# Attention back half: phase-scoped SBUF and PSUM pools, row-split probability transposes into a four-bank PSUM tile, and values matmuls run in two halves

A Trainium2 kernel in Tile, reviewed for correctness before it was run.

## The reference

~~~python
import jax, jax.numpy as jnp
from jax import lax
import numpy as np
D_MODEL = 1024
BATCH = 1
SEQ = 1024
DEPTH = 2
N_META = 16
D_MIX = 1024
FOURIER_HEADS = 4
FOURIER_HEAD_DIM = 64
D_FOURIER = FOURIER_HEADS * FOURIER_HEAD_DIM
POOL_WINDOWS = (2, 4, 8, 16)
N_POOL_GROUPS = 4
POOL_GROUP_DIM = 64
D_POOL = N_POOL_GROUPS * POOL_GROUP_DIM
MLA_HEADS = 4
QK_NOPE_DIM = 128
QK_ROPE_DIM = 64
V_HEAD_DIM = 128
D_ATTN = MLA_HEADS * V_HEAD_DIM
Q_LORA_RANK = 384
KV_LORA_RANK = 256
ROPE_THETA = 10000.0
QUERY_BLOCK = 128
NORM_EPS = 1e-6
IN_SIZES = (D_FOURIER, D_FOURIER, D_POOL, D_POOL, Q_LORA_RANK, KV_LORA_RANK, QK_ROPE_DIM, D_ATTN)
D_IN = 2 * D_FOURIER + 2 * D_POOL + Q_LORA_RANK + KV_LORA_RANK + QK_ROPE_DIM + D_ATTN
kernel_name = "hymba_fnet_pool_mla_encoder"
def rms_norm(x, w):
    xf = x.astype(jnp.float32)
    y = xf * lax.rsqrt(jnp.mean(xf * xf, axis=-1, keepdims=True) + NORM_EPS)
    return (y * w.astype(jnp.float32)).astype(x.dtype)
def rope_tables(length):
    inv = 1.0 / (ROPE_THETA ** (jnp.arange(0, QK_ROPE_DIM, 2, dtype=jnp.float32) / QK_ROPE_DIM))
    ang = jnp.arange(length, dtype=jnp.float32)[:, None] * inv[None, :]
    return jnp.cos(ang), jnp.sin(ang)
def apply_rope(t, cos, sin):
    tf = t.astype(jnp.float32)
    half = QK_ROPE_DIM // 2
    t1, t2 = tf[..., :half], tf[..., half:]
    out = jnp.concatenate([t1 * cos - t2 * sin, t2 * cos + t1 * sin], axis=-1)
    return out.astype(t.dtype)
def fourier_mix(f_in, fourier_w):
    B, L, _ = f_in.shape
    xf = f_in.reshape(B, L, FOURIER_HEADS, FOURIER_HEAD_DIM).astype(jnp.float32)
    y = jnp.fft.fft2(xf, axes=(1, 3), norm="ortho").real.astype(f_in.dtype)
    y = jnp.einsum('blhc,hcd->blhd', y, fourier_w)
    return y.reshape(B, L, D_FOURIER)
def pool_mix(p_in, pool_w, pool_scale):
    B, L, _ = p_in.shape
    xg = p_in.reshape(B, L, N_POOL_GROUPS, POOL_GROUP_DIM).astype(jnp.float32)
    cs = jnp.concatenate([jnp.zeros((B, 1, N_POOL_GROUPS, POOL_GROUP_DIM), jnp.float32),
                          jnp.cumsum(xg, axis=1)], axis=1)
    idx = jnp.arange(L)
    outs = []
    for g, w in enumerate(POOL_WINDOWS):
        lo = jnp.clip(idx - w // 2, 0, L)
        hi = jnp.clip(idx + w // 2, 0, L)
        s = cs[:, hi, g] - cs[:, lo, g]
        cnt = (hi - lo).astype(jnp.float32)[None, :, None]
        outs.append(s / cnt - xg[:, :, g])
    y = jnp.stack(outs, axis=2).astype(p_in.dtype)
    y = jnp.einsum('blgc,gcd->blgd', y, pool_w).reshape(B, L, D_POOL)
    return y * pool_scale
def mla_mix(c_q, c_kv, k_r, q_norm_w, w_uq, kv_norm_w, w_ukv, cos, sin):
    B, L, _ = c_q.shape
    dq = QK_NOPE_DIM + QK_ROPE_DIM
    q = (rms_norm(c_q, q_norm_w) @ w_uq).reshape(B, L, MLA_HEADS, dq)
    q = jnp.concatenate([q[..., :QK_NOPE_DIM],
                         apply_rope(q[..., QK_NOPE_DIM:], cos[None, :, None], sin[None, :, None])], axis=-1)
    kv = (rms_norm(c_kv, kv_norm_w) @ w_ukv).reshape(B, L, MLA_HEADS, QK_NOPE_DIM + V_HEAD_DIM)
    k_nope, v = kv[..., :QK_NOPE_DIM], kv[..., QK_NOPE_DIM:]
    k_rope = apply_rope(k_r, cos[None], sin[None])
    k = jnp.concatenate([k_nope, jnp.broadcast_to(k_rope[:, :, None, :], (B, L, MLA_HEADS, QK_ROPE_DIM))], axis=-1)
    scale = dq ** -0.5
    def attend(qb):
        s = jnp.einsum('bqhd,bkhd->bhqk', qb, k).astype(jnp.float32) * scale
        p = jax.nn.softmax(s, axis=-1).astype(v.dtype)
        return jnp.einsum('bhqk,bkhd->bqhd', p, v)
    o_meta = attend(q[:, :N_META])
    n_blk = (L - N_META) // QUERY_BLOCK
    qb = jnp.moveaxis(q[:, N_META:].reshape(B, n_blk, QUERY_BLOCK, MLA_HEADS, dq), 1, 0)
    o = lax.map(attend, qb)
    o = jnp.moveaxis(o, 0, 1).reshape(B, L - N_META, MLA_HEADS, V_HEAD_DIM)
    return jnp.concatenate([o_meta, o], axis=1).reshape(B, L, D_ATTN)
def setup_inputs(seed: int = 0) -> dict:
    key = jax.random.key(seed)
    ks = jax.random.split(key, 13)
    f32 = jnp.float32
    nrm = lambda k, shape, fan: jax.random.normal(k, shape, f32) * (fan ** -0.5)
    return {
        "x": jax.random.normal(ks[0], (BATCH, SEQ, D_MODEL), f32),
        "meta_tokens": jax.random.normal(ks[1], (N_META, D_MODEL), f32),
        "norm_w": 1.0 + 0.02 * jax.random.normal(ks[2], (DEPTH, D_MODEL), f32),
        "w_in": nrm(ks[3], (DEPTH, D_MODEL, D_IN), D_MODEL),
        "fourier_w": nrm(ks[4], (DEPTH, FOURIER_HEADS, FOURIER_HEAD_DIM, FOURIER_HEAD_DIM), FOURIER_HEAD_DIM),
        "pool_w": nrm(ks[5], (DEPTH, N_POOL_GROUPS, POOL_GROUP_DIM, POOL_GROUP_DIM), POOL_GROUP_DIM),
        "pool_scale": 1.0 + 0.02 * jax.random.normal(ks[6], (DEPTH, D_POOL), f32),
        "q_norm_w": 1.0 + 0.02 * jax.random.normal(ks[7], (DEPTH, Q_LORA_RANK), f32),
        "w_uq": nrm(ks[8], (DEPTH, Q_LORA_RANK, MLA_HEADS * (QK_NOPE_DIM + QK_ROPE_DIM)), Q_LORA_RANK),
        "kv_norm_w": 1.0 + 0.02 * jax.random.normal(ks[9], (DEPTH, KV_LORA_RANK), f32),
        "w_ukv": nrm(ks[10], (DEPTH, KV_LORA_RANK, MLA_HEADS * (QK_NOPE_DIM + V_HEAD_DIM)), KV_LORA_RANK),
        "w_out": nrm(ks[11], (DEPTH, D_MIX, D_MODEL), D_MIX),
        "final_norm_w": 1.0 + 0.02 * jax.random.normal(ks[12], (D_MODEL,), f32),
    }
def reference(x, meta_tokens, norm_w, w_in, fourier_w, pool_w, pool_scale, q_norm_w, w_uq,
              kv_norm_w, w_ukv, w_out, final_norm_w):
    B = x.shape[0]
    h = jnp.concatenate([jnp.broadcast_to(meta_tokens[None].astype(x.dtype), (B, N_META, D_MODEL)), x], axis=1)
    L = h.shape[1]
    cos, sin = rope_tables(L)
    split_idx = np.cumsum(IN_SIZES)[:-1].tolist()
    for l in range(DEPTH):
        u = rms_norm(h, norm_w[l]) @ w_in[l]
        f_in, f_gate, p_in, p_gate, c_q, c_kv, k_r, a_gate = jnp.split(u, split_idx, axis=-1)
        y_f = fourier_mix(f_in, fourier_w[l])
        y_p = pool_mix(p_in, pool_w[l], pool_scale[l])
        y_a = mla_mix(c_q, c_kv, k_r, q_norm_w[l], w_uq[l], kv_norm_w[l], w_ukv[l], cos, sin)
        mix = jnp.concatenate([y_f * jax.nn.silu(f_gate),
                               y_p * jax.nn.silu(p_gate),
                               y_a * jax.nn.silu(a_gate)], axis=-1)
        h = h + mix @ w_out[l]
    return rms_norm(h, final_norm_w)[:, N_META:]
_drawn_inputs = setup_inputs
def setup_inputs(seed=0):
    import zlib
    import numpy as np
    out = dict(_drawn_inputs(seed))
    spreads = {}
    factors = {'norm_w': 4.224,
     'pool_scale': 7.785,
     'q_norm_w': 8.0,
     'kv_norm_w': 8.0,
     'final_norm_w': 2.888}
    for name, (base, spread) in spreads.items():
        noise = np.random.default_rng([zlib.crc32(name.encode()), seed]).standard_normal(out[name].shape)
        drawn = base * np.exp(spread * noise) if base else spread * noise
        out[name] = __import__('jax').numpy.asarray(drawn.astype(out[name].dtype))
    for name, factor in factors.items():
        out[name] = (out[name] * factor).astype(out[name].dtype)
    return out
~~~

## The kernel before

This version passed the check below.

Parts that the change does not touch are left out, as marked.

~~~python
import math
from contextlib import ExitStack
import concourse.bass as bass
import concourse.tile as tile
from concourse import mybir
from concourse.masks import make_identity
from concourse._compat import with_exitstack
F32 = mybir.dt.float32
F32R = mybir.dt.float32r
AF = mybir.ActivationFunctionType
ALU = mybir.AluOpType
AX = mybir.AxisListType
P = 128
L = 1040
META = 16
DEPTH = 2
D = 1024
KC = D // P
HEADS = 4
EPS = 1e-6
SCALE = 192.0 ** -0.5
NF = 262
COL = dict(f=0, fg=256, p=512, pg=768, cq=1024, ckv=1408, kr=1664, ag=1728)
FULL = [(0, 348), (348, 348), (696, 344)]
REAL = [(0, 512), (512, 512)]
V_NORM, V_PS, V_Q, V_KV, V_FIN = 0, 16, 20, 26, 30
NVEC = 38
def fp(ap):
    return ap.bitcast(F32)
@with_exitstack
def hymba_encoder(ctx: ExitStack, tc: tile.TileContext, ht, win, wkr, vecs, fw, pw, wuq, wuk, wuv,
                  wout, cos_t, sin_t, dft_t, feat_t, fix_t, out):
    nc = tc.nc
    ctr = [0]
    def nm(s):
        ctr[0] += 1
        return f"{s}_{ctr[0]}"
    const = ctx.enter_context(tc.tile_pool(name="const", bufs=1))
    sl_pool = ctx.enter_context(tc.tile_pool(name="slabs", bufs=NSLAB))
    w_pool = ctx.enter_context(tc.tile_pool(name="weights", bufs=7))
    k2_pool = ctx.enter_context(tc.tile_pool(name="mid", bufs=NMID))
    sm_pool = ctx.enter_context(tc.tile_pool(name="small", bufs=4))
    psum = ctx.enter_context(tc.tile_pool(name="psum", bufs=6, space=bass.MemoryType.PSUM))
    dram = ctx.enter_context(tc.tile_pool(name="scratch", bufs=1, space=bass.MemoryType.DRAM))
    def slab(name, dt=F32, shape=(P, 1056)):
        return sl_pool.tile(list(shape), dt, tag="slab", name=nm(name))
    def mid(name, shape, dt=F32R):
        return k2_pool.tile(list(shape), dt, tag="mid", name=nm(name))
    def small(name, shape, bufs=4):
        return sm_pool.tile(list(shape), F32, tag=name, name=nm(name), bufs=bufs)
    def bank(tag="mm"):
        return psum.tile([P, 512], F32, tag=tag, name=nm(tag), bufs=NMM if tag == "mm" else 8 - NMM)
    def mm(o, a, b, first, last):
        nc.tensor.matmul(o, a, b, start=first, stop=last)
    def mm3(o, wh, wl, xh, xl, first, last):
        mm(o, wh, xh, first, False)
        mm(o, wh, xl, False, False)
        mm(o, wl, xh, False, last)
    def hilo(hi, lo, src):
        nc.scalar.copy(hi, src)
        nc.vector.tensor_tensor(lo, src, fp(hi), ALU.subtract)
    wide = const.tile([P, 512], F32R, name="ones")
    nc.vector.memset(fp(wide), 1.0)
    ones = wide[:, 0:P]
    warm = bank("t")
    for _ in range(NWARM):
        mm(warm, ones, wide, True, True)
    del warm
    ident = const.tile([P, P], F32, name="ident")
    make_identity(nc, ident)
    vec = const.tile([P, NVEC], F32, name="vec")
    fix = const.tile([P, 2, 16], F32, name="fix")
    turn = const.tile([P, 2], F32, name="turn")
    iv = ident[:, 0:96].rearrange("p (a t c) -> p t a c", a=3, t=2)
    def col(base, i):
        return vec[:, base + i:base + i + 1]
    jobs = []
    for l in range(DEPTH):
        for name in ("ckv", "kr", "p", "pg", "f", "fg", "ag", "cq"):
            if name == "kr":
                for hf in range(2):
                    jobs.append(("kr", wkr[l, :, 4 * hf:4 * hf + 4, :], 4, 64))
                continue
            halves = [(t, hf) for t in range({"ag": 4, "cq": 3}.get(name, 2)) for hf in range(2)]
            if l == 0 and name == "ckv":
                halves = [(0, 0), (1, 0), (0, 1), (1, 1)]
            for t, hf in halves:
# ... lines 88 to 102 left out
    def w_load(upto):
        while pos[0] < min(upto, len(jobs)):
            kind, src, k, m = jobs[pos[0]]
            t = w_pool.tile([P, k, m], F32, tag="raw", name=nm("wraw"), bufs=3)
# ... lines 107 to 109 left out
    def w_split(upto):
        while pos[1] < min(upto, len(jobs)):
            i = pos[1]
            kind, src, k, m = jobs[i]
            r = raw.pop(i)
            if kind == "kr":
                t = w_pool.tile([P, k, 2 * m], F32R, tag="whl", name=nm("whl"))
                hilo(t[:, :, 0:m], t[:, :, m:2 * m], r)
                split[i] = (t, None)
            elif kind == "pair":
                t = slab("wp", F32R, (P, 2, k, m))
                hilo(t[:, 0], t[:, 1], r)
                split[i] = (t[:, 0], t[:, 1])
            else:
                hi = w_pool.tile([P, k, m], F32R, tag="whl", name=nm("whi"))
                lo = w_pool.tile([P, k, m], F32R, tag="whl", name=nm("wlo"))
                hilo(hi, lo, r)
                split[i] = (hi, lo)
            pos[1] += 1
    def w_get():
        i = pos[2]
        ahead = i + 1
        while ahead < min(i + 3, len(jobs)) and jobs[ahead][0] != "pair":
            ahead += 1
        w_load(ahead)
        w_split(ahead)
        w_load(ahead + 2)
        pos[2] += 1
        return split.pop(i)
    def inv_rms(ssq, n, count, eps_row=None, alloc=None, mul=1.0, more=()):
        alloc = alloc or slab
        v, y, t = alloc("v"), alloc("y"), alloc("nt")
        if n > 512:
            sh, sl = alloc("sh", F32R), alloc("sl", F32R)
            hilo(sh[:, :n], sl[:, :n], ssq[:, :n])
        for c0, m in (FULL if n == L else REAL if n == L - META else [(0, n)]):
            b = bank("t")
            if n > 512:
                mm(b[:, :m], ones, sh[:, c0:c0 + m], True, False)
                mm(b[:, :m], ones, sl[:, c0:c0 + m], False, True)
            else:
                parts = [ssq] + list(more)
                for i, q in enumerate(parts):
                    mm(b[:, :m], fp(ones), q[:, c0:c0 + m], i == 0, i == len(parts) - 1)
            if eps_row is None:
                nc.vector.tensor_scalar(v[:, c0:c0 + m], b[:, :m], 1.0 / count, EPS, ALU.mult, ALU.add)
            else:
                nc.vector.scalar_tensor_tensor(v[:, c0:c0 + m], b[:, :m], 1.0 / count, eps_row[:, c0:c0 + m],
                                               ALU.mult, ALU.add)
        nc.scalar.activation(y[:, :n], v[:, :n], AF.Abs_reciprocal_sqrt)
        nc.scalar.activation(t[:, :n], y[:, :n], AF.Square)
        nc.vector.scalar_tensor_tensor(t[:, :n], t[:, :n], -0.5 * mul, v[:, :n], ALU.mult, ALU.mult)
        nc.vector.scalar_tensor_tensor(y[:, :n], t[:, :n], 1.5 * mul, y[:, :n], ALU.add, ALU.mult)
        return v, y
    def add_square(acc, x, n):
        q = slab("sq")
        nc.scalar.activation(q[:, :n], x[:, :n], AF.Square)
        if acc is None:
            return q
        nc.vector.tensor_tensor(acc[:, :n], acc[:, :n], q[:, :n], ALU.add)
        return acc
    def norm_in(l, k, hh, hl, h):
        w = col(V_NORM, 8 * l + k)
        nc.scalar.activation(hh, h, AF.Copy, scale=w)
        nc.vector.scalar_tensor_tensor(hl, h, w, fp(hh), ALU.mult, ALU.subtract)
    h1_d = dram.tile([KC, P, L], F32, name="h1_d")
    part_d = [dram.tile([KC, P, L], F32, name=f"part_d{l}") for l in range(DEPTH)]
    gate_d = [dram.tile([HEADS, P, L], F32, name=f"gate_d{l}") for l in range(DEPTH)]
# ... lines 178 to 180 left out
    for i in range(2):
        kind, src, k, m = jobs[i]
        first.append((src, w_pool.tile([P, k, m], F32, tag="raw", name=nm("wraw"), bufs=3),
                      w_pool.tile([P, k, m], F32R, tag="whl", name=nm("whi")),
                      w_pool.tile([P, k, m], F32R, tag="whl", name=nm("wlo"))))
    def first_load(i, ks):
        src, r, hi, lo = first[i]
        nc.sync.dma_start(r[:, ks], src[:, ks])
    def first_split(i, ks):
        src, r, hi, lo = first[i]
        hilo(hi[:, ks], lo[:, ks], r[:, ks])
    for k in range(KC):
        h = slab("h")
        if k == 0:
            first_load(0, slice(0, 1))
            first_load(1, slice(0, 1))
        for c0, n in (FULL if k == 0 else [(0, L)]):
            q = nc.scalar if k == 0 and c0 < 696 else nc.sync
            q.dma_start(h[:, c0:c0 + n], ht[k, :, c0:c0 + n])
        if k == 1:
            first_load(0, slice(1, 4))
            first_load(1, slice(1, 4))
            pos[0] = 2
        hs.append(h)
        if k == 3:
            w_load(3)
    for k in range(KC):
        hh, hl = slab("hh", F32R), slab("hl", F32R)
        if k == 0:
            first_split(0, slice(0, 1))
        for c0, n in (FULL if k == 0 else [(0, L)]):
            norm_in(0, k, hh[:, c0:c0 + n], hl[:, c0:c0 + n], hs[k][:, c0:c0 + n])
            if k == 0 and c0 == 0:
                first_split(1, slice(0, 1))
        HH.append((hh, hl))
        if k == 0:
            for src, r, hi, lo in first:
                nc.gpsimd.tensor_copy(hi[:, 1, 0:1], fp(hh[:, 1000:1001]))
            first_split(0, slice(1, 4))
            first_split(1, slice(1, 4))
            for i in range(2):
                split[i] = first[i][2:]
            pos[1] = 2
            del first
    for h in hs:
        ssq = add_square(ssq, h, L)
    hs = []
    nc.sync.dma_start(fix, fix_t)
    for l in range(DEPTH):
        off = 0 if l == 0 else META
        NQ = L - off
        CQ = FULL if l == 0 else REAL
        h_src = ht if l == 0 else h1_d
        def in_tile(chunks, o0, evac):
            bs = [bank() for _ in chunks]
            for hf in range(2):
                hi, lo = w_get()
                for (c0, n), b in zip(chunks, bs):
                    for kk in range(4):
                        k = 4 * hf + kk
                        xh = HH[k][0][:, o0 + c0:o0 + c0 + n]
                        xl = HH[k][1][:, o0 + c0:o0 + c0 + n]
# ... lines 243 to 245 left out
            for (c0, n), b in zip(chunks, bs):
                evac(b[:, :n], c0, n)
        def run(gen):
            for _ in gen:
                pass
        def raw_tile(chunks, o0):
            z = slab("z")
            return z, in_tile(chunks, o0, lambda b, c0, n: nc.scalar.copy(z[:, c0:c0 + n], b))
        def scaled_tile(chunks, o0, shift=0, fn=None):
            z = slab("u")
            def evac(b, c0, n):
                o = z[:, shift + c0:shift + c0 + n]
                nc.vector.tensor_tensor(o, b, R[:, o0 + c0:o0 + c0 + n], ALU.mult)
                if fn is not None:
                    nc.scalar.activation(o, o, fn)
            return z, in_tile(chunks, o0, evac)
        def tile_now(pair):
            run(pair[1])
            return pair[0]
        zk = []
        if l == 0:
            zk = [slab("z"), slab("z")]
            bs = [[bank() for _ in FULL] for _ in range(2)]
            for hf in range(2):
                ws = [w_get(), w_get()]
# ... lines 271 to 276 left out
            for z, bt in zip(zk, bs):
                for (c0, n), b in zip(FULL, bt):
                    nc.scalar.copy(z[:, c0:c0 + n], b[:, :n])
            del ws, bs
            vh, R = inv_rms(ssq, L, D)
        else:
            zk.append(tile_now(raw_tile(FULL, 0)))
            vh, R = inv_rms(ssq, L, D)
            zk.append(tile_now(raw_tile(FULL, 0)))
        er = slab("er")
        nc.vector.tensor_scalar(er[:, :L], vh[:, :L], EPS, None, ALU.mult)
        s = add_square(add_square(None, zk[0], L), zk[1], L)
        del vh, ssq
        kz = slab("kz")
        ktmp = slab("ktmp")
        bs = [bank() for _ in FULL]
        for hf in range(2):
            t, _ = w_get()
            for ci, (c0, n) in enumerate(FULL):
                for kk in range(4):
                    k = 4 * hf + kk
                    b = bs[ci]
                    if k == 0:
                        mm(b[:, :n], t[:, kk, :], HH[k][0][:, c0:c0 + n], True, False)
                    mm(b[0:64, :n], t[:, kk, 0:64], HH[k][1][:, c0:c0 + n], False, False)
                    if k > 0:
                        mm(b[:, :n], t[:, kk, :], HH[k][0][:, c0:c0 + n], False, k == KC - 1)
        for (c0, n), b in zip(FULL, bs):
            nc.scalar.copy(ktmp[0:64, c0:c0 + n], b[64:128, :n])
            nc.vector.tensor_tensor(kz[0:64, c0:c0 + n], b[0:64, :n], ktmp[0:64, c0:c0 + n], ALU.add)
        nc.vector.tensor_tensor(kz[0:64, :L], kz[0:64, :L], R[0:64, :L], ALU.mult)
        ka, kb = slab("ka"), slab("kb")
        for i in range(4):
# ... lines 310 to 313 left out
        nc.sync.dma_start(sn[:, :L], sin_t)
        del kz, ktmp
        def normed(z, s, n, count, wbase, er_ap, mul=1.0):
            _, rr = inv_rms(s, n, count, er_ap, mul=mul)
# ... lines 318 to 372 left out
        MIX = [None] * 4
# ... lines 374 to 388 left out
        FH = []
# ... lines 390 to 411 left out
        FG = [tile_now(scaled_tile(CQ, off, fn=AF.Silu))]
# ... lines 413 to 430 left out
        Y = [slab("y0"), slab("y1")]
# ... lines 432 to 524 left out
        for t in range(3):
# ... lines 526 to 528 left out
            if t == 0:
                CK = parts_of(zk, L)
                del zk
            if t == 1:
                KRH, KRL = slab("krh", F32R), slab("krl", F32R)
                hilo(KRH[:, :L], KRL[:, :L], ka[:, :L])
                del ka
        del HH, z
        def nope(src, kc, chunks, name):
            hi, lo = slab(name + "h", F32R), slab(name + "l", F32R)
            wh, wl = w_get()
            for c0, n in chunks:
                b = bank()
                for k in range(kc):
                    mm3(b[:, :n], wh[:, k, :], wl[:, k, :], src[k][0][:, c0:c0 + n], src[k][1][:, c0:c0 + n],
                        k == 0, k == kc - 1)
                hilo(hi[:, c0:c0 + n], lo[:, c0:c0 + n], b[:, :n])
            return hi, lo
        KN = [nope(CK, 2, FULL, "kn") for _ in range(HEADS)]
        for o in range(KC):
            h = slab("hres")
            nc.sync.dma_start(h[:, :NQ], h_src[o, :, off:off + NQ])
            wh, wl = w_get()
            for c0, n in CQ:
                b = bank()
                for k in range(4):
                    mm3(b[:, :n], wh[:, k, :], wl[:, k, :], MIX[k][0][:, c0:c0 + n], MIX[k][1][:, c0:c0 + n],
                        k == 0, k == 3)
                nc.vector.tensor_tensor(h[:, c0:c0 + n], h[:, c0:c0 + n], b[:, :n], ALU.add)
            nc.sync.dma_start(part_d[l][o, :, :NQ], h[:, :NQ])
            del h
            if o == 0:
                normed(zq, s, NQ, 384, V_Q + 3 * l, er[:, off:off + NQ], SCALE)
                del s, er
            if o == 3:
                CQN = parts_of(zq, NQ)
                del zq
        del MIX
        cs, sn = slab("cos"), slab("sin")
        nc.sync.dma_start(cs[:, :NQ], cos_t[:, off:off + NQ])
# ... lines 569 to 571 left out
        w1, w2 = w_get(), w_get()
        for c0, n in CQ:
            r = slice(c0, c0 + n)
            b1, b2 = bank(), bank()
            for b, (wh, wl) in ((b1, w1), (b2, w2)):
                for k in range(3):
                    mm3(b[:, :n], wh[:, k, :], wl[:, k, :], CQN[k][0][:, r], CQN[k][1][:, r], k == 0, k == 2)
            nc.vector.tensor_tensor(q1[:, r], b1[:, :n], cs[:, r], ALU.mult)
            nc.vector.tensor_tensor(tb[:, r], b1[:, :n], sn[:, r], ALU.mult)
            nc.vector.tensor_tensor(ta[:, r], b2[:, :n], sn[:, r], ALU.mult)
            nc.vector.tensor_tensor(q2[:, r], b2[:, :n], cs[:, r], ALU.mult)
        nc.vector.tensor_tensor(q1[:, :NQ], q1[:, :NQ], ta[:, :NQ], ALU.subtract)
        nc.vector.tensor_tensor(q2[:, :NQ], q2[:, :NQ], tb[:, :NQ], ALU.add)
        del ta, tb, cs, sn
        parts = []
        for q in (q1, q2):
            hi, lo = slab("qrh", F32R), slab("qrl", F32R)
            hilo(hi[:, :NQ], lo[:, :NQ], q[:, :NQ])
            parts += [hi, lo]
        del q1, q2, q, hi, lo
        QR = []
        for h in range(HEADS):
            t = slab("qr", F32R)
            for i, src in enumerate(parts):
                nc.sync.dma_start(fp(t[32 * i:32 * i + 32, :NQ]), fp(src[32 * h:32 * h + 32, :NQ]))
            QR.append(t)
        del parts, src, t
        crh = const.tile([P, 2, 96], F32R, name=nm("crh"), tag="crh")
        crl = const.tile([P, 2, 96], F32R, name=nm("crl"), tag="crl")
        for i, t in enumerate((crh, crl)):
            for k in range(2):
                for r in range(0, 96, 16):
                    nc.vector.tensor_copy(t[:, k, r:r + 16], fp(CK[k][i][:, 1024:1040]))
        wv = [w_get() for _ in range(2)]
        VV = []
        vr = [const.tile([96, 512], F32R, name=nm("vr"), tag=f"vr{t}") for t in range(2)]
# ... lines 608 to 610 left out
        for c in range(9):
            b = bank()
            m = 96 if c == 8 else P
            for k in range(2):
# ... lines 615 to 618 left out
                mm3(b[0:m, :], xh, xl, wv[k][0][:, 0, :], wv[k][1][:, 0, :], k == 0, k == 1)
            if c == 8:
                for t in range(2):
                    nc.scalar.activation(vr[t], b[0:96, :], AF.Copy, scale=turn[0:96, t:t + 1])
                    nc.vector.scalar_tensor_tensor(vr[t][64:96, :], b[64:96, :], turn[64:96, t:t + 1],
                                                   fp(vr[t][64:96, :]), ALU.mult, ALU.subtract)
            else:
                v = slab("v", F32R, (P, 2, 512))
                hilo(v[:, 0, :], v[:, 1, :], b)
                VV.append(v)
        del CK, wv
        QN = [nope(CQN, 3, CQ, "qn") for _ in range(2)]
        groups = [(h, g, [256 * g, 256 * g + P]) for h in range(HEADS) for g in range(4)]
        def scores(h, c):
            qs = slice(c, c + P)
            (qh, ql), (kh, kl) = QN[h], KN[h]
            mx = small("mx", [P, 4])
            bs = []
            for i, (c0, n) in enumerate(FULL):
                ks = slice(c0, c0 + n)
                o = bank()[:, :n]
                mm(o, qh[:, qs], kh[:, ks], True, False)
                mm(o, qh[:, qs], kl[:, ks], False, False)
                mm(o, ql[:, qs], kh[:, ks], False, False)
                mm(o, QR[h][:, qs], KRH[:, ks], False, False)
                mm(o, QR[h][:, qs], KRL[:, ks], False, True)
                nc.vector.tensor_reduce(mx[:, i:i + 1], o, AX.X, ALU.max)
                bs.append(o)
            nc.vector.tensor_reduce(mx[:, 3:4], mx[:, 0:3], AX.X, ALU.max, negate=True)
            return P, mx, bs
        def rest_parts():
            q3, qr3 = mid("q3", [P, 4, P]), mid("qr3", [P, 64])
            nc.gpsimd.memset(fp(q3), 0.0)
            for h in range(HEADS):
                r = slice(16 * h, 16 * h + 16)
                nc.gpsimd.tensor_copy(q3[:, h, 16 * h:16 * h + 16], fp(QN[h][0][:, 1024:1040]))
                nc.gpsimd.tensor_copy(q3[:, h, 64 + 16 * h:80 + 16 * h], fp(QN[h][1][:, 1024:1040]))
                nc.gpsimd.tensor_copy(qr3[:, r], fp(QR[h][:, 1024:1040]))
            return q3, qr3
        def scores_rest(parts):
            q3, qr3 = parts
            mx = small("mx", [P, 4])
            s3, bs = slab("s3"), []
            for i, (c0, n) in enumerate(FULL):
                ks = slice(c0, c0 + n)
                b = bank()
                o, s = b[0:64, :n], s3[0:64, ks]
                for h in range(HEADS):
                    if h == 0:
                        mm(b[:, :n], q3[:, h, :], KN[h][0][:, ks], True, False)
                    mm(o, q3[:, h, 0:64], KN[h][1][:, ks], False, False)
                mm(o, qr3, KRH[:, ks], False, False)
                mm(o, qr3, KRL[:, ks], False, False)
                for h in range(1, HEADS):
                    mm(b[:, :n], q3[:, h, :], KN[h][0][:, ks], False, h == HEADS - 1)
                nc.scalar.copy(s, b[64:128, :n])
                nc.vector.tensor_tensor(s, o, s, ALU.add)
                nc.vector.tensor_reduce(mx[0:64, i:i + 1], s, AX.X, ALU.max)
                bs.append(s)
            nc.vector.tensor_reduce(mx[0:64, 3:4], mx[0:64, 0:3], AX.X, ALU.max, negate=True)
            return 64, mx, bs, s3
        def transposes_rest(p):
            t3 = sm_pool.tile([P, 2, 8, 64], F32R, tag="t3", name=nm("t3"), bufs=1)
            r3 = sm_pool.tile([16, 2, 64], F32R, tag="r3", name=nm("r3"), bufs=1)
            b = bank("t")
            bv = b.rearrange("p (a c) -> p a c", a=8)
            for kc in range(8):
                nc.tensor.transpose(bv[:, kc, :], p[0:64, kc * P:(kc + 1) * P], ident[0:64, 0:64])
            hilo(t3[:, 0], t3[:, 1], bv)
            b = bank("t")
            nc.tensor.transpose(b[0:16, 0:64], p[0:64, 1024:1040], ident[0:64, 0:64])
            hilo(r3[:, 0, :], r3[:, 1, :], b[0:16, 0:64])
            return t3, r3
        def soft(sc, rem=None):
            m, mx, bs, *own = sc
            p = own[0] if own else slab("p")
            sums = small("sums", [P, 4])
            for i, (c0, n) in enumerate(FULL):
                nc.scalar.activation(p[0:m, c0:c0 + n], bs[i], AF.Exp, bias=mx[0:m, 3:4],
                                     accum_out=sums[0:m, i:i + 1])
            nc.vector.tensor_reduce(sums[0:m, 3:4], sums[0:m, 0:3], AX.X, ALU.add)
            nc.vector.reciprocal(sums[0:m, 3:4], sums[0:m, 3:4])
            if rem is None:
                nc.vector.tensor_scalar(p[0:m, :L], p[0:m, :L], sums[0:m, 3:4], None, ALU.mult)
            else:
                nc.scalar.activation(rem, p[:, 1024:1040], AF.Copy, scale=sums[:, 3:4])
                nc.vector.tensor_scalar(p[:, :1024], p[:, :1024], sums[:, 3:4], None, ALU.mult)
            return p
        def transposes(grp, which):
            h, g, rem, ps, pt = grp
            extra = l == 0 and g == 3
            hr = slice(16 * h, 16 * h + 16)
            for kp in which:
                b = bank("t")
                if kp == 4:
                    nc.tensor.transpose(b[0:32, 0:P], rem, ident)
                    pr = sm_pool.tile([96, P], F32R, tag="pr", name=nm("pr"), bufs=2)
                    nc.scalar.copy(pr[0:32, :], b[0:32, 0:P])
                    nc.scalar.copy(pr[64:96, :], fp(pr[0:32, :]))
                    nc.vector.tensor_tensor(pr[32:64, :], b[0:32, 0:P], fp(pr[0:32, :]), ALU.subtract)
                    pt[4] = [pr]
                    if extra:
                        pe_ = sm_pool.tile([96, 16], F32R, tag="pe", name=nm("pe"), bufs=1)
                        nc.gpsimd.memset(fp(pe_), 0.0)
                        for r, i in ((0, 0), (32, 1), (64, 0)):
                            nc.gpsimd.tensor_copy(pe_[r:r + 16, :], fp(rest[1][:, i, hr]))
                        pt[4].append(pe_)
                    continue
                hi, lo = mid("pth", [P, 2, 272]), mid("ptl", [P, 2, 272])
                bv = b.rearrange("p (a c) -> p a c", a=2)
                for a in range(2):
                    kc = 2 * kp + a
                    for t in range(2):
                        nc.tensor.transpose(bv[:, a, t * P:(t + 1) * P], ps[t][:, kc * P:(kc + 1) * P], ident)
                hilo(hi[:, :, 0:256], lo[:, :, 0:256], bv)
                if extra:
                    for i, t in enumerate((hi, lo)):
                        nc.gpsimd.tensor_copy(t[:, :, 256:272], fp(rest[0][:, i, 2 * kp:2 * kp + 2, hr]))
                pt[kp] = (hi, lo)
        gate, mixa, WP = {}, {}, []
        def values(grp):
            h, g, _, _, pt = grp
            c = 256 * g
            n = min(256 if l or g < 3 else 272, NQ - c)
            if h not in mixa:
                mixa[h] = (slab("mah", F32R), slab("mal", F32R))
            b = bank()
            vs = slice(h * P, h * P + P)
            for kc in range(8):
                ph, pl = pt[kc // 2][0][:, kc % 2, 0:n], pt[kc // 2][1][:, kc % 2, 0:n]
                mm(b[:, :n], VV[kc][:, 0, vs], ph, kc == 0, False)
                mm(b[:, :n], VV[kc][:, 0, vs], pl, False, False)
                mm(b[:, :n], VV[kc][:, 1, vs], ph, False, False)
            mm(b[:, 0:P], vr[0][:, vs], pt[4][0], False, False)
            if n > 256:
                mm(b[:, 256:n], vr[0][:, vs], pt[4][1], False, False)
            mm(b[:, P:256], vr[1][:, vs], pt[4][0], False, True)
            m = small("om", [P, 272], 2)
            nc.vector.tensor_tensor(m[:, :n], b[:, :n], gate[h][:, c:c + n], ALU.mult)
            hi, lo = mixa[h]
            hilo(hi[:, c:c + n], lo[:, c:c + n], m[:, :n])
        CO = [(0, 256), (256, 256), (512, 264), (776, 264)] if l == 0 else [(256 * i, 256) for i in range(4)]
        last = l + 1 == DEPTH
        HN, ssn, sq_end = [], None, []
        def out_mm(ci, o):
            c0, n = CO[ci]
            b = bank()
            for k in range(4):
                mm3(b[:, :n], WP[o][0][:, k, :], WP[o][1][:, k, :], mixa[k][0][:, c0:c0 + n],
                    mixa[k][1][:, c0:c0 + n], k == 0, k == 3)
            return b
        def out_load(ci, q):
            c0, n = CO[ci]
            t = slab("hq", shape=(P, 4, 264))
            nc.sync.dma_start(t[:, :, :n], part_d[l][4 * q:4 * q + 4, :, c0:c0 + n].rearrange("o p n -> p o n"))
            return t
        def out_evac(ci, o, b, t):
            c0, n = CO[ci]
            cs_ = slice(c0, c0 + n)
            h = t[:, o % 4, :n]
            nc.vector.tensor_tensor(h, h, b[:, :n], ALU.add)
            if not last:
                norm_in(l + 1, o, HN[o][0][:, cs_], HN[o][1][:, cs_], h)
            if o == 0:
                nc.scalar.activation(ssn[:, cs_], h, AF.Square)
            else:
                q = mid("sq", [P, 272], F32)
                nc.scalar.activation(q[:, :n], h, AF.Square)
                if last and ci == 3 and o >= 6:
                    sq_end.append(q)
                    return
                eng = nc.vector if last and ci == 3 else nc.gpsimd
                eng.tensor_tensor(ssn[:, cs_], ssn[:, cs_], q[:, :n], ALU.add)
            if last and ci < 3:
                nc.scalar.activation(h, h, AF.Copy, scale=col(V_FIN, o))
            if not last and o % 4 == 3:
                nc.sync.dma_start(h1_d[o - 3:o + 1, :, cs_].rearrange("o p n -> p o n"), t[:, :, :n])
        def final_rms(ci):
            c0, n = CO[ci]
            return inv_rms(ssn[:, c0:c0 + n], n, D, more=sq_end, alloc=lambda s_, dt=F32: mid(s_, [P, 272], dt))[1]
        def final_out(ci, ts, r):
            c0, n = CO[ci]
            for o in range(KC):
                h = ts[o // 4][:, o % 4, :n]
                eng = nc.gpsimd if ci == 2 or o in (1, 3, 5) else nc.vector
                eng.tensor_tensor(h, h, r[:, :n], ALU.mult)
                if o % 2 == 1:
                    nc.sync.dma_start(out[o - 1:o + 1, :, c0:c0 + n].rearrange("o p n -> p o n"),
                                      ts[o // 4][:, o % 4 - 1:o % 4 + 1, :n])
        prev, pend, rest = None, None, None
        for gi, (h, g, tiles) in enumerate(groups):
            if g == 0:
                gate[h] = slab("gate")
                nc.sync.dma_start(gate[h][:, :NQ], gate_d[l][h, :, :NQ])
            cur = (h, g, small("rm", [P, 32], 3), [], [None] * 5)
            sc = scores(h, tiles[0])
            if gi == 0:
                cur[3].append(soft(sc, cur[2][:, 0:16]))
                QN.append(nope(CQN, 3, CQ, "qn"))
            if pend is not None:
                values(pend)
                if pend[1] == 3:
                    gate.pop(pend[0])
            if gi > 0:
                cur[3].append(soft(sc, cur[2][:, 0:16]))
            if prev is not None:
                transposes(prev, (0, 1))
            sc = scores(h, tiles[1])
            if gi == 0:
                QN.append(nope(CQN, 3, CQ, "qn"))
                del CQN
                if l == 0:
                    rest = rest_parts()
            if prev is not None:
                transposes(prev, (2, 3))
            if l == 0 and gi == 2:
                cur[3].append(soft(sc, cur[2][:, 16:32]))
                sc = scores_rest(rest)
                transposes(prev, (4,))
                rest = soft(sc)
            else:
                if prev is not None:
                    transposes(prev, (4,))
                cur[3].append(soft(sc, cur[2][:, 16:32]))
            if prev is not None:
                prev[3].clear()
            if l == 0 and gi == 3:
                rest = transposes_rest(rest)
            if g == 3:
                QN[h] = KN[h] = QR[h] = None
            if gi >= 12:
                WP += [w_get(), w_get()]
            pend, prev = prev, cur
        del QN, KN, QR, KRH, KRL
        values(pend)
        tq = out_load(0, 0)
        early = [out_mm(0, o) for o in range(3)]
        transposes(prev, (0, 1, 2, 3, 4))
        prev[3].clear()
        early.append(out_mm(0, 3))
        values(prev)
        del VV, prev, cur, pend, rest
        gate.clear()
        if not last:
            HN += [(slab("hh", F32R), slab("hl", F32R)) for _ in range(KC)]
        ssn = slab("ssq")
        fin, r = None, None
        for ci in range(4):
            ts = []
            for o in range(KC):
                if o % 4 == 0:
                    t = tq if tq is not None else out_load(ci, o // 4)
                    tq = None
                    ts.append(t)
                b = early.pop(0) if early else out_mm(ci, o)
                out_evac(ci, o, b, t)
                if o == 1 and fin is not None:
                    r = final_rms(ci - 1)
            if last:
                if fin is not None:
                    final_out(ci - 1, fin, r)
                fin = ts
            del t, ts
        if last:
            for o in range(KC):
                h = fin[o // 4][:, o % 4, :CO[3][1]]
                nc.scalar.activation(h, h, AF.Copy, scale=col(V_FIN, o))
            final_out(3, fin, final_rms(3))
        else:
            HH, ssq = HN, ssn
        del mixa, WP, HN, ssn, fin, r
NSLAB = 36
NMID = 10
NMM = 6
NWARM = 8
TILE_OF = dict(f=0, fg=2, p=4, pg=6, cq=8, ckv=11, ag=13)
def _tables():
    import numpy as np
    def parts(x):
        hi = x.astype(np.float32)
        def r12(v):
            m, e = np.frexp(v)
            return np.ldexp(np.rint(m * 4096.0) / 4096.0, e)
        hi = r12(x)
        lo = r12(x - hi)
        return hi.astype(np.float32), lo.astype(np.float32)
    inv = np.float32(1.0) / (10000.0 ** (np.arange(0, 64, 2) / 64)).astype(np.float32)
    ang = (np.arange(L, dtype=np.float32)[:, None] * inv[None, :]).astype(np.float64)
    cos_t = np.tile(np.cos(ang).astype(np.float32).T, (4, 1))
    sin_t = np.tile(np.sin(ang).astype(np.float32).T, (4, 1))
# ... lines 909 to 932 left out
    fix = np.ones((P, 2, 16), np.float32)
    for g, w in enumerate((2, 4, 8, 16)):
        r = slice(64 * (g % 2), 64 * (g % 2) + 64)
        for s in range(16):
            i = s if s < 8 else L - 16 + s
# ... lines 938 to 940 left out
def layout(x, meta_tokens, norm_w, w_in, fourier_w, pool_w, pool_scale, q_norm_w, w_uq, kv_norm_w, w_ukv,
# ... lines 942 to 957 left out
    for j in range(2):
        for b in range(2):
            s = slice(64 * b, 64 * b + 64)
            fw[:, j, s, s] = fourier_w[:, 2 * j + b]
            pw[:, j, s, s] = pool_w[:, 2 * j + b]
# ... lines 963 to 973 left out
_INS = ["ht", "win", "wkr", "vecs", "fw", "pw", "wuq", "wuk", "wuv", "wout", "cos_t", "sin_t", "dft_t", "feat_t",
        "fix_t"]
def kernel(**inputs):
# ... lines 977 to 982 left out
    for name in _INS:
        a = np.ascontiguousarray(lay[name])
        arrays[f"in_{name}"] = a
        args.append(nc.dram_tensor(f"in_{name}", a.shape, mybir.dt.from_np(a.dtype), kind="ExternalInput").ap())
    args.append(nc.dram_tensor("out_0", (KC, P, L - META), F32, kind="ExternalOutput").ap())
# ... lines 988 to 993 left out
~~~

## The change

The version splits each layer into a front and a back phase. Each phase has its own SBUF and PSUM pools, so the attention half can trade the front's 6+2 bank layout for four "mm" banks and one four-bank transpose tile. Probability tiles are transposed as two 64-row halves that occupy different PE row groups and write different banks, and they are evicted four key chunks at a time. `values` becomes a generator, so its two halves interleave with scores, softmax and evictions. The last output chunk reads its norm factor from PSUM on VectorE, while GpSimd uses the SBUF copy.

~~~diff
--- before.py
+++ after.py
@@ -37,20 +37,30 @@
         return f"{s}_{ctr[0]}"
     const = ctx.enter_context(tc.tile_pool(name="const", bufs=1))
     sl_pool = ctx.enter_context(tc.tile_pool(name="slabs", bufs=NSLAB))
     w_pool = ctx.enter_context(tc.tile_pool(name="weights", bufs=7))
-    k2_pool = ctx.enter_context(tc.tile_pool(name="mid", bufs=NMID))
     sm_pool = ctx.enter_context(tc.tile_pool(name="small", bufs=4))
-    psum = ctx.enter_context(tc.tile_pool(name="psum", bufs=6, space=bass.MemoryType.PSUM))
     dram = ctx.enter_context(tc.tile_pool(name="scratch", bufs=1, space=bass.MemoryType.DRAM))
     def slab(name, dt=F32, shape=(P, 1056)):
         return sl_pool.tile(list(shape), dt, tag="slab", name=nm(name))
+    phase = []
+    def open_phase(name, bufs):
+        cms = [tc.tile_pool(name=nm(name), bufs=bufs, reuse_waits="tile"),
+               tc.tile_pool(name=nm(name + "_psum"), bufs=2, space=bass.MemoryType.PSUM, reuse_waits="tile")]
+        phase[:] = [name, cms] + [c.__enter__() for c in cms]
+    def close_phase():
+        for c in reversed(phase[1]):
+            c.__exit__(None, None, None)
     def mid(name, shape, dt=F32R):
-        return k2_pool.tile(list(shape), dt, tag="mid", name=nm(name))
+        return phase[2].tile(list(shape), dt, tag="mid", name=nm(name))
+    def pbuf(name, shape, dt=F32R):
+        return phase[2].tile(list(shape), dt, tag="part", name=nm(name), bufs=NPART)
     def small(name, shape, bufs=4):
         return sm_pool.tile(list(shape), F32, tag=name, name=nm(name), bufs=bufs)
     def bank(tag="mm"):
-        return psum.tile([P, 512], F32, tag=tag, name=nm(tag), bufs=NMM if tag == "mm" else 8 - NMM)
+        front = phase[0] == "front"
+        tag = tag if front else "mm"
+        return phase[3].tile([P, 512], F32, tag=tag, name=nm(tag), bufs=(6 if front else 4) if tag == "mm" else 2)
     def mm(o, a, b, first, last):
         nc.tensor.matmul(o, a, b, start=first, stop=last)
     def mm3(o, wh, wl, xh, xl, first, last):
         mm(o, wh, xh, first, False)
@@ -58,8 +68,9 @@
         mm(o, wl, xh, False, last)
     def hilo(hi, lo, src):
         nc.scalar.copy(hi, src)
         nc.vector.tensor_tensor(lo, src, fp(hi), ALU.subtract)
+    open_phase("front", NMID)
     wide = const.tile([P, 512], F32R, name="ones")
     nc.vector.memset(fp(wide), 1.0)
     ones = wide[:, 0:P]
     warm = bank("t")
@@ -226,8 +237,10 @@
         ssq = add_square(ssq, h, L)
     hs = []
     nc.sync.dma_start(fix, fix_t)
     for l in range(DEPTH):
+        if l > 0:
+            open_phase("front", NMID)
         off = 0 if l == 0 else META
         NQ = L - off
         CQ = FULL if l == 0 else REAL
         h_src = ht if l == 0 else h1_d
@@ -627,8 +640,11 @@
                 hilo(v[:, 0, :], v[:, 1, :], b)
                 VV.append(v)
         del CK, wv
         QN = [nope(CQN, 3, CQ, "qn") for _ in range(2)]
+        b = b1 = b2 = o = None
+        close_phase()
+        open_phase("back", NSQ)
         groups = [(h, g, [256 * g, 256 * g + P]) for h in range(HEADS) for g in range(4)]
         def scores(h, c):
             qs = slice(c, c + P)
             (qh, ql), (kh, kl) = QN[h], KN[h]
@@ -646,9 +662,10 @@
                 bs.append(o)
             nc.vector.tensor_reduce(mx[:, 3:4], mx[:, 0:3], AX.X, ALU.max, negate=True)
             return P, mx, bs
         def rest_parts():
-            q3, qr3 = mid("q3", [P, 4, P]), mid("qr3", [P, 64])
+            q3 = phase[2].tile([P, 5, P], F32R, tag="q3", name=nm("q3"), bufs=1)
+            qr3, q3 = q3[:, 4, 0:64], q3[:, 0:4, :]
             nc.gpsimd.memset(fp(q3), 0.0)
             for h in range(HEADS):
                 r = slice(16 * h, 16 * h + 16)
                 nc.gpsimd.tensor_copy(q3[:, h, 16 * h:16 * h + 16], fp(QN[h][0][:, 1024:1040]))
@@ -703,59 +720,82 @@
             else:
                 nc.scalar.activation(rem, p[:, 1024:1040], AF.Copy, scale=sums[:, 3:4])
                 nc.vector.tensor_scalar(p[:, :1024], p[:, :1024], sums[:, 3:4], None, ALU.mult)
             return p
-        def transposes(grp, which):
+        def transposes(grp):
             h, g, rem, ps, pt = grp
-            extra = l == 0 and g == 3
-            hr = slice(16 * h, 16 * h + 16)
-            for kp in which:
-                b = bank("t")
-                if kp == 4:
-                    nc.tensor.transpose(b[0:32, 0:P], rem, ident)
-                    pr = sm_pool.tile([96, P], F32R, tag="pr", name=nm("pr"), bufs=2)
-                    nc.scalar.copy(pr[0:32, :], b[0:32, 0:P])
-                    nc.scalar.copy(pr[64:96, :], fp(pr[0:32, :]))
-                    nc.vector.tensor_tensor(pr[32:64, :], b[0:32, 0:P], fp(pr[0:32, :]), ALU.subtract)
-                    pt[4] = [pr]
-                    if extra:
-                        pe_ = sm_pool.tile([96, 16], F32R, tag="pe", name=nm("pe"), bufs=1)
-                        nc.gpsimd.memset(fp(pe_), 0.0)
-                        for r, i in ((0, 0), (32, 1), (64, 0)):
-                            nc.gpsimd.tensor_copy(pe_[r:r + 16, :], fp(rest[1][:, i, hr]))
-                        pt[4].append(pe_)
-                    continue
-                hi, lo = mid("pth", [P, 2, 272]), mid("ptl", [P, 2, 272])
-                bv = b.rearrange("p (a c) -> p a c", a=2)
-                for a in range(2):
-                    kc = 2 * kp + a
+            tt = phase[3].tile([P, 4, 512], F32, tag="tt", name=nm("tt"), bufs=1)
+            for kq in range(2):
+                b = tt[:, 2 * kq:2 * kq + 2, :]
+                for a in range(4):
+                    ks = slice((4 * kq + a) * P, (4 * kq + a + 1) * P)
                     for t in range(2):
-                        nc.tensor.transpose(bv[:, a, t * P:(t + 1) * P], ps[t][:, kc * P:(kc + 1) * P], ident)
-                hilo(hi[:, :, 0:256], lo[:, :, 0:256], bv)
-                if extra:
-                    for i, t in enumerate((hi, lo)):
-                        nc.gpsimd.tensor_copy(t[:, :, 256:272], fp(rest[0][:, i, 2 * kp:2 * kp + 2, hr]))
-                pt[kp] = (hi, lo)
+                        for r in range(2):
+                            rows = slice(64 * r, 64 * r + 64)
+                            o = b[:, r, 64 * (2 * a + t):64 * (2 * a + t) + 64]
+                            nc.tensor.transpose(o, ps[t][rows, ks], ident[rows, rows])
+                pt[kq] = b
+        def evict(grp, kq):
+            h, g, rem, ps, pt = grp
+            b = pt[kq]
+            hi, lo = pbuf("pth", [P, 2, 4, 136]), pbuf("ptl", [P, 2, 4, 136])
+            for r in range(2):
+                hilo(hi[:, r, :, 0:P], lo[:, r, :, 0:P], b[:, r, :].rearrange("p (a c) -> p a c", a=4))
+            if l == 0 and g == 3:
+                for i, t in enumerate((hi, lo)):
+                    for r in range(2):
+                        c = 16 * h + 8 * r
+                        nc.gpsimd.tensor_copy(t[:, r, :, P:136], fp(rest[0][:, i, 4 * kq:4 * kq + 4, c:c + 8]))
+            pt[kq] = (hi, lo)
+        def last_keys(grp, b=None):
+            h, g, rem, ps, pt = grp
+            b = bank() if b is None else b
+            nc.tensor.transpose(b[0:32, 0:P], rem, ident)
+            pr = sm_pool.tile([96, P], F32R, tag="pr", name=nm("pr"), bufs=2)
+            nc.scalar.copy(pr[0:32, :], b[0:32, 0:P])
+            nc.scalar.copy(pr[64:96, :], fp(pr[0:32, :]))
+            nc.vector.tensor_tensor(pr[32:64, :], b[0:32, 0:P], fp(pr[0:32, :]), ALU.subtract)
+            pt[2] = [pr]
+            if l == 0 and g == 3:
+                pe_ = sm_pool.tile([96, 16], F32R, tag="pe", name=nm("pe"), bufs=1)
+                nc.gpsimd.memset(fp(pe_), 0.0)
+                for r, i in ((0, 0), (32, 1), (64, 0)):
+                    nc.gpsimd.tensor_copy(pe_[r:r + 16, :], fp(rest[1][:, i, 16 * h:16 * h + 16]))
+                pt[2].append(pe_)
+            ps.clear()
         gate, mixa, WP = {}, {}, []
         def values(grp):
             h, g, _, _, pt = grp
             c = 256 * g
             n = min(256 if l or g < 3 else 272, NQ - c)
             if h not in mixa:
                 mixa[h] = (slab("mah", F32R), slab("mal", F32R))
             b = bank()
+            bv = b[:, :n].rearrange("p (r w) -> p r w", r=2)
             vs = slice(h * P, h * P + P)
             for kc in range(8):
-                ph, pl = pt[kc // 2][0][:, kc % 2, 0:n], pt[kc // 2][1][:, kc % 2, 0:n]
-                mm(b[:, :n], VV[kc][:, 0, vs], ph, kc == 0, False)
-                mm(b[:, :n], VV[kc][:, 0, vs], pl, False, False)
-                mm(b[:, :n], VV[kc][:, 1, vs], ph, False, False)
-            mm(b[:, 0:P], vr[0][:, vs], pt[4][0], False, False)
+                if kc == 4:
+                    yield
+                ph, pl = (q[:, :, kc % 4, 0:n // 2] for q in pt[kc // 4])
+                mm(bv, VV[kc][:, 0, vs], ph, kc == 0, False)
+                mm(bv, VV[kc][:, 0, vs], pl, False, False)
+                mm(bv, VV[kc][:, 1, vs], ph, False, False)
+                if kc % 4 == 3:
+                    ph = pl = pt[kc // 4] = None
+            pr = pt[2][0].rearrange("k (r w) -> k r w", r=2)
+            mm(bv[:, :, 0:64], vr[0][:, vs], pr, False, False)
             if n > 256:
-                mm(b[:, 256:n], vr[0][:, vs], pt[4][1], False, False)
-            mm(b[:, P:256], vr[1][:, vs], pt[4][0], False, True)
+                mm(bv[:, :, P:136], vr[0][:, vs], pt[2][1].rearrange("k (r w) -> k r w", r=2), False, False)
+            mm(bv[:, :, 64:P], vr[1][:, vs], pr, False, True)
             m = small("om", [P, 272], 2)
-            nc.vector.tensor_tensor(m[:, :n], b[:, :n], gate[h][:, c:c + n], ALU.mult)
+            def by_half(x):
+                return x.rearrange("p (t r c) -> p r t c", t=2, r=2)
+            nc.vector.tensor_tensor(by_half(m[:, 0:256]), bv[:, :, 0:P].rearrange("p r (t c) -> p r t c", t=2),
+                                    by_half(gate[h][:, c:c + 256]), ALU.mult)
+            if n > 256:
+                w8 = "p (r w) -> p r w"
+                nc.vector.tensor_tensor(m[:, 256:n].rearrange(w8, r=2), bv[:, :, P:136],
+                                        gate[h][:, c + 256:c + n].rearrange(w8, r=2), ALU.mult)
             hi, lo = mixa[h]
             hilo(hi[:, c:c + n], lo[:, c:c + n], m[:, :n])
         CO = [(0, 256), (256, 256), (512, 264), (776, 264)] if l == 0 else [(256 * i, 256) for i in range(4)]
         last = l + 1 == DEPTH
@@ -794,70 +834,76 @@
             if not last and o % 4 == 3:
                 nc.sync.dma_start(h1_d[o - 3:o + 1, :, cs_].rearrange("o p n -> p o n"), t[:, :, :n])
         def final_rms(ci):
             c0, n = CO[ci]
-            return inv_rms(ssn[:, c0:c0 + n], n, D, more=sq_end, alloc=lambda s_, dt=F32: mid(s_, [P, 272], dt))[1]
+            return inv_rms(ssn[:, c0:c0 + n], n, D, more=sq_end, alloc=lambda s_, dt=F32: pbuf(s_, [P, 272], dt))[1]
         def final_out(ci, ts, r):
             c0, n = CO[ci]
+            end = ci == 3
+            if end:
+                rp = bank("t")
+                nc.vector.tensor_copy(rp[:, :n], r[:, :n])
             for o in range(KC):
                 h = ts[o // 4][:, o % 4, :n]
-                eng = nc.gpsimd if ci == 2 or o in (1, 3, 5) else nc.vector
-                eng.tensor_tensor(h, h, r[:, :n], ALU.mult)
+                if ci == 2 or o in (1, 3, 5):
+                    nc.gpsimd.tensor_tensor(h, h, r[:, :n], ALU.mult)
+                else:
+                    nc.vector.tensor_tensor(h, h, (rp if end else r)[:, :n], ALU.mult)
                 if o % 2 == 1:
                     nc.sync.dma_start(out[o - 1:o + 1, :, c0:c0 + n].rearrange("o p n -> p o n"),
                                       ts[o // 4][:, o % 4 - 1:o % 4 + 1, :n])
-        prev, pend, rest = None, None, None
+        def turn_over(grp):
+            transposes(grp)
+            evict(grp, 0)
+            last_keys(grp)
+        prev, pend, rest, gen = None, None, None, iter(())
         for gi, (h, g, tiles) in enumerate(groups):
             if g == 0:
                 gate[h] = slab("gate")
                 nc.sync.dma_start(gate[h][:, :NQ], gate_d[l][h, :, :NQ])
-            cur = (h, g, small("rm", [P, 32], 3), [], [None] * 5)
+            cur = (h, g, small("rm", [P, 32], 3), [], [None] * 3)
             sc = scores(h, tiles[0])
+            if pend is not None:
+                gen = values(pend)
+                next(gen)
+            cur[3].append(soft(sc, cur[2][:, 0:16]))
+            if pend is not None:
+                evict(pend, 1)
             if gi == 0:
-                cur[3].append(soft(sc, cur[2][:, 0:16]))
-                QN.append(nope(CQN, 3, CQ, "qn"))
-            if pend is not None:
-                values(pend)
-                if pend[1] == 3:
-                    gate.pop(pend[0])
-            if gi > 0:
-                cur[3].append(soft(sc, cur[2][:, 0:16]))
-            if prev is not None:
-                transposes(prev, (0, 1))
-            sc = scores(h, tiles[1])
-            if gi == 0:
-                QN.append(nope(CQN, 3, CQ, "qn"))
+                QN += [nope(CQN, 3, CQ, "qn") for _ in range(2)]
                 del CQN
                 if l == 0:
                     rest = rest_parts()
-            if prev is not None:
-                transposes(prev, (2, 3))
+            if gi == 1:
+                turn_over(prev)
+            sc = scores(h, tiles[1])
+            run(gen)
+            if pend is not None and pend[1] == 3:
+                gate.pop(pend[0])
+            cur[3].append(soft(sc, cur[2][:, 16:32]))
+            if gi > 1:
+                turn_over(prev)
             if l == 0 and gi == 2:
-                cur[3].append(soft(sc, cur[2][:, 16:32]))
-                sc = scores_rest(rest)
-                transposes(prev, (4,))
-                rest = soft(sc)
-            else:
-                if prev is not None:
-                    transposes(prev, (4,))
-                cur[3].append(soft(sc, cur[2][:, 16:32]))
-            if prev is not None:
-                prev[3].clear()
+                rest = soft(scores_rest(rest))
             if l == 0 and gi == 3:
                 rest = transposes_rest(rest)
             if g == 3:
                 QN[h] = KN[h] = QR[h] = None
             if gi >= 12:
                 WP += [w_get(), w_get()]
             pend, prev = prev, cur
         del QN, KN, QR, KRH, KRL
-        values(pend)
         tq = out_load(0, 0)
-        early = [out_mm(0, o) for o in range(3)]
-        transposes(prev, (0, 1, 2, 3, 4))
-        prev[3].clear()
-        early.append(out_mm(0, 3))
-        values(prev)
+        early = [out_mm(0, 0)]
+        evict(pend, 1)
+        run(values(pend))
+        transposes(prev)
+        evict(prev, 0)
+        early.append(out_mm(0, 1))
+        evict(prev, 1)
+        last_keys(prev, phase[3].tile([P, 4, 512], F32, tag="tt", name=nm("tt"), bufs=1)[:, 0, :])
+        run(values(prev))
+        del gen
         del VV, prev, cur, pend, rest
         gate.clear()
         if not last:
             HN += [(slab("hh", F32R), slab("hl", F32R)) for _ in range(KC)]
@@ -886,11 +932,15 @@
             final_out(3, fin, final_rms(3))
         else:
             HH, ssq = HN, ssn
         del mixa, WP, HN, ssn, fin, r
+        b = h = None
+        sq_end.clear()
+        close_phase()
 NSLAB = 36
 NMID = 10
-NMM = 6
+NSQ = 3
+NPART = 4
 NWARM = 8
 TILE_OF = dict(f=0, fg=2, p=4, pg=6, cq=8, ckv=11, ag=13)
 def _tables():
     import numpy as np
~~~

## The check

The check is the build for the chip, then a run in the instruction-level simulator with its race detector on. The run must end, and the outputs must be finite and agree with the reference within bounds. The ways it can end:

A. it passes
B. a data race: two accesses to the same memory (SBUF, PSUM or DRAM) that nothing orders, a PSUM bank conflict among them
C. a semaphore race: a wait that different increments can meet, or an increment or clear that is not ordered with a wait and can change what the wait sees
D. deadlock or hang: instructions wait on each other for ever, whether the build finds the cycle, the simulator stops, or the run times out
E. NaN or inf turns up in an output or on the way
F. wrong values: finite, but they differ from the reference by more than the check allows
G. a read of memory that was never written or still holds another tile's data, or an access out of bounds
H. the build refuses the kernel: no space, an operand or instruction that the hardware rules do not allow, or a check of the builder such as low-precision accumulation
I. the chip stops the program with an error

## The review, before the run

**PSUM capacity.** Front keeps 6 "mm" + 2 "t". Back has 4 "mm" plus `tt` at `[P, 4, 512]` fp32, which is 4 banks, so 8 in all. `bank("t")` maps to "mm" in the back phase.

**"mm" order with 4 slots.** From `gi` 2 on, the order is three scores banks, one `values` bank V, three scores banks, then `last_keys`.
- V stays open across the second scores: 1+3 = 4.
- Its second half needs only `evict(pend, 1)` and the `pr` made a trip earlier, so no "mm" slot is involved.
- `scores_rest` and `transposes_rest` come after V closes.
- The tail order is E0, V14, E1, V15, at most three live.
- The old `sc` still names three banks while the next `scores` runs. The earlier version kept `b` and `sc` the same way with six banks (1+3+3 = 7) and passed, so slots appear to follow accessors.

**Slabs (36), the tightest resource.**
- `gi` 0: KN 8, two QN 4, QR 4, KR 2, VV 8, CQN 6, gate 1, p 1 = 34. The third QN makes 36. The fourth must wait for CQN, whose last readers are its own matmuls. Those need three banks of four, so CQN is freed and the eviction proceeds.
- `gi` 2: 33 live, plus p, mah, mal = 36. The second p waits for `transposes(g1)`. That needs only `tt`, freed by `evict(g0, 1)`, so there is no cycle. Then s3 brings the count back to 36, as before.
- `gi` 3: p waits for `transposes(g2)`, which waits for `evict(g1, 1)`, whose "part" slots were freed by `values(g0)`.

**"part" (4) and `tt` (1).** Each group uses 2+2 buffers. `next(gen)` consumes the first pair and `run(gen)` the second, before `turn_over(prev)` writes again. `tt` is rewritten only after `evict(pend, 1)`. `final_rms` takes three per call. "mid" with 3 holds the two `sq_end` tiles and one more.

**PE row groups.** The halves start at partitions 0 and 64, with `ident[rows, rows]` matching. Row tiles of one bank may not write together (the Trainium skill, PSUM page). Here `o = b[:, r, ...]` sends r=0 and r=1 to different banks throughout, so no bank sees both. Evictions of banks 0–1 overlap PE writes only to banks 2–3.

**Layout.** Column `64*(2a+t)+c` of half r becomes `hi[:, r, a, 64t+c]`, which is query 128t+64r+c.
- `bv` is (r, t, c). `by_half` reads m and gate as (t r c) permuted to (r t c), which agrees.
- `pr` split as (r, w) goes to `bv[:, :, 0:64]` for tile 0 and `bv[:, :, 64:P]` for tile 1.
- The 16 extra queries go to r = i // 8, columns 128–135, in `evict`, in `pe_` and in the final multiply. All three agree.
- The product uses three free dimensions, which is legal.

**Accumulation.** One start at kc 0 covers all n columns. Nothing else starts a group in that bank before the stop.

**Unwritten bytes.** Columns 128–135 are read only when n = 272, which is where they are filled. `q3[:, 4, 64:]` is never read. `rest` becomes a tuple at `gi` 3 and is first used at `gi` 4.

**Tail.** `rp` is an fp32 write to PSUM with one PSUM input per VectorE op. GpSimd uses `r`.

**Least trust: SBUF space and pool turnover.** The back pool is 3×1088 + 4×4352 + 2560 = 23232 bytes. The earlier mid pool was about 10×2176 = 21760.
- Visible tiles add up to 152064 slabs, 20480 weights, about 8500 const and about 8500 small. With the back pool that is roughly 212800.
- The usable size is about 208 KiB = 212992 (the Trainium skill, SBUF page), so the fit is within a few hundred bytes. Left-out const tiles could break it. The odd `NSQ = 3` suggests sizing to the limit.
- Reuse across phases rests on `reuse_waits="tile"` ordering each new tile after every old tile it overlaps. Names such as `sc` and `bt` still refer to old banks when a pool closes.

**Numerics.** The same hi/lo products are summed; only the layout changed.

Chances: A 0.70, B 0.05, C 0.01, D 0.07, E 0.01, F 0.03, G 0.03, H 0.09, I 0.01.

Forecast: A

## The result

The version passed the check. It also gave the right result on a Trainium2 chip.

## Why

**Row halves and PSUM banks.** Each 128-row probability tile is transposed as two 64-row halves, which sit on different PE row groups. The line `o = b[:, r, 64 * (2 * a + t):64 * (2 * a + t) + 64]` indexes the bank by `r`. Rows 0–63 therefore always write one bank of the pair and rows 64–127 the other. Indexing the bank by `t` instead would have put both row groups in one bank, the case the hardware does not arbitrate (not run).

**One `tt` slot.** The four-bank tile is written by `transposes` and read by `evict(grp, 0)` and `evict(grp, 1)`. The second read falls one trip later, or in the tail. `evict(pend, 1)` precedes `turn_over(prev)` in the loop, and `evict(prev, 1)` precedes the tail's last `tt` tile. The tile is always drained before its next first write.

**"part" slots.** One group needs 2 + 2 buffers, and `NPART = 4`. `values` reads the first pair before its `yield` and the second pair after it. `run(gen)` comes before the next group's `evict(grp, 0)`. In the tail, `final_rms` takes `v`, `y` and `t` while the previous `r` is still named, so even if that `r` still holds its slot, 3 + 1 = 4 fits.

**"mm" banks.** Four slots carry one open `values` bank and three score banks. The open bank needs nothing from "mm" to finish: its second half reads "part" tiles and a `pr` made a trip earlier.

**Slabs at `gi` 3, layer 0.** This is the tightest point found in the printed lines.
- KN 8, QN 8, QR 4, KR 2 and VV 8 make 30. With one gate and two `mixa` tiles the count is 33. The two `p` tiles of group 2 and `s3` bring it to 36, which is `NSLAB`.
- The waiter is the first `soft` of this trip, which must write a new `p`.
- The holder of group 2's `p` tiles is `transposes(prev)`, later in code, after the second `scores`.
- The second `scores` needs banks that the waiting `soft` still has to read. `transposes_rest`, which would free `s3`, needs an "mm" bank behind that `scores`.
- The way out is `transposes(prev)`. It writes `tt`, a different tag, so it may run ahead of the second `scores`. Beyond group 2's finished `p` tiles it needs `evict(pend, 1)`, whose "part" slots `values` of group 0 has released.

The build found no deadlock, which agrees with this. Had those transposes taken "mm" banks, with that tag still at four slots, they would have stood behind the second `scores`, and the chain would close (not run).

**Layout.** Half r holds query 128t + 64r + c at column 64t + c. The gate multiply undoes this with `"p (t r c) -> p r t c"`. The last-key matmuls use `bv[:, :, 0:64]` and `bv[:, :, 64:P]`. The 16 extra queries are split by 8 identically in `evict`, in `pe_` and in the final multiply. Leaving the last-key output at `b[:, 0:P]` would have given finite but wrong sums (not run).

**Accumulation.** In `values`, only kc 0 starts the group. It covers all n columns, including 128–135 of each half when n = 272.

**Not settled.** No run isolates any of these places. The slab count and the SBUF total rest on visible lines only. The build shows that the space suffices, but not by how much. How `reuse_waits="tile"` orders the back phase after the front is not shown; the clean race report and the right chip result show only that it sufficed here.

## On a chip

A simulator pass leaves open whether concurrent row-tile writes really keep apart in PSUM: the Trainium skill's PSUM page says a clash raises an error or, with very few columns, silently gives wrong sums, and although the check names PSUM bank conflicts, nothing shown says that this covers two TensorE writes. The code keeps the halves in separate banks, and the chip run gave the right result; its timing margin is not shown.

## The review in hindsight

The forecast of A was right. What decided it was closing the single-slot and layout questions by lines: "`tt` is rewritten only after `evict(pend, 1)`", the bank index `r` for the two row groups, and the mapping "query 128t+64r+c", followed through `pr`, `pe_` and the gate multiply.

One step was thinner than it read, and one count needs a note. For `gi` 3 the review says "p waits for `transposes(g2)`, which waits for `evict(g1, 1)`". It does not note that `transposes(g2)` stands after the second `scores` in code, and that this `scores` is itself blocked on banks the waiting `soft` must read. The chain is open because `tt` is a tag of its own and may be written ahead of "mm".

"`final_rms` takes three per call" is right per call and does not count the previous `r`, still named while the next call allocates. If that `r` is counted as held, the need is four, exactly `NPART`; if slots follow accessors, as the review inferred, its readers come earlier in code and its slot can be released.

The 0.09 on H was reasonable: with lines left out, a sum within a few hundred bytes of the limit could not be closed by reading.

## What to carry to other kernels

When work moves to the end of a loop trip, recount each tag at the fullest trip. Place every waiter and holder in code order, and check that the instruction freeing a slot does not itself stand behind the waiter through some other tag. When a transpose is split across PE row groups, check that the bank index follows the row half. Then trace the permuted column order through every later reader, small remainder operands included.
